# A change to a kernel

A Trainium2 kernel in raw Bass. Each change is traced through the code before it is run; then its result is given, and at the end why.

## The inputs

From the reference program:

~~~python
D_MODEL = 1024
BATCH = 1
SEQ = 512
DEPTH = 1
GROUP_HEADS = 4
HEAD_DIM = 64
GROUP_WIDTH = GROUP_HEADS * HEAD_DIM
N_GROUPS = 4
D_MIX = N_GROUPS * GROUP_WIDTH
IN_SIZES = (GROUP_WIDTH, GROUP_WIDTH, GROUP_WIDTH, GROUP_WIDTH, GROUP_HEADS, GROUP_HEADS, GROUP_WIDTH, GROUP_WIDTH, GROUP_WIDTH, GROUP_WIDTH, GROUP_WIDTH, GROUP_WIDTH, GROUP_WIDTH, GROUP_WIDTH, GROUP_WIDTH, GROUP_WIDTH)
N_IN = sum(IN_SIZES)
MLSTM_F_OFFSET = 4 * GROUP_WIDTH + GROUP_HEADS
MLSTM_CHUNK = 64
HGRN_CHUNK = 64
SCONV_WIDTH = 3
MOBA_BLOCK = 256
MOBA_TOPK = 3
MOBA_QCHUNK = 32
REL_BUCKETS = 32
REL_MAX_DIST = 128
N_MEM = 256
CROSS_HEADS = 4
CROSS_HEAD_DIM = 128
CROSS_WIDTH = CROSS_HEADS * CROSS_HEAD_DIM
D_FF = 2816
FFN_CONV_WIDTH = 3
RMS_EPS = 1e-6
NEG_BIG = -1e30
DEPTH_2 = 2
A_Q_HEADS = 8
A_KV_HEADS = 2
A_GROUP = A_Q_HEADS // A_KV_HEADS
A_WINDOW = 128
A_BLOCK = 128
B_HEADS = 8
GRID_W = 64
NA_KH = 8
NA_KW = 16
RET_HEADS = 8
RET_DK = D_MODEL // RET_HEADS
RET_CHUNK = 128
def setup_inputs(seed=0):
    out = dict(first_inputs(seed))
    for name, value in second_inputs(seed + 1).items():
        if name != "x":
            out[name + "_2"] = value
    return out
def setup_inputs(seed=0):
    import zlib
    import numpy as np
    out = dict(_drawn_inputs(seed))
    spreads = {}
    factors = {'mlstm_norm': 3.037,
     'hgrn_norm': 2.92,
     'ffn_conv_b': 8.0,
     'attn_norm_e_2': 8.0,
     'q_norm_a_2': 8.0,
     'k_norm_a_2': 8.0,
     'sink_a_2': 6.083,
     'q_norm_b_2': 8.0,
     'k_norm_b_2': 8.0,
     'rpb_b_2': 8.0,
     'ret_norm_o_2': 4.645,
     'ret_gn_o_2': 8.0,
     'mlp_norm_2': 3.254}
    for name, (base, spread) in spreads.items():
        noise = np.random.default_rng([zlib.crc32(name.encode()), seed]).standard_normal(out[name].shape)
        drawn = base * np.exp(spread * noise) if base else spread * noise
        out[name] = jnp.asarray(drawn.astype(out[name].dtype))
    for name, factor in factors.items():
        out[name] = (out[name] * factor).astype(out[name].dtype)
    return out
~~~

## The kernel

This version passes the check below. Parts that the changes do not touch are left out, as marked.

~~~python
from contextlib import ExitStack
import numpy as np
import concourse.bass as bass
from concourse import mybir
F32 = mybir.dt.float32
F32R = mybir.dt.float32r
U32 = mybir.dt.uint32
ALU = mybir.AluOpType
ACT = mybir.ActivationFunctionType
AX_X = mybir.AxisListType.X
AX_XY = mybir.AxisListType.XY
P = 128
D = 1024
KT = D // P
# ... lines 15 to 27 left out
FF1_PARTS = (8, 8, 6)
# ... lines 29 to 32 left out
RH = 8
KV_EARLY = 6
# ... lines 35 to 55 left out
FIRST = {}
_n = 0
for _name, _count in ORDER:
    FIRST[_name] = _n
    _n += _count
UNITS = _n
RING = 4
FILL_START, FILL_LEVELS, FILL_MLSTM = 3, (0, 1, 2, 3, 4, 5), 5
W_IN_P = 28
FIRST_BLOCKS = (22, 23, 24, 25, 20, 21, 26, 27)
# ... lines 66 to 123 left out
def build(nc, x_in, mem_in, w_in, par_in, con_in, moba_in, alibi_in, na_in, dist_in, out):
    with ExitStack() as ctx:
        def sb(name, shape, dt=F32):
            return ctx.enter_context(nc.sbuf_tensor(name, shape, dt))
        def sem(name):
            return ctx.enter_context(nc.semaphore(name))
        gemm_ps = ctx.enter_context(nc.psum_tensor("gemm_ps", [P, 2, N], F32))
        score_ps = ctx.enter_context(nc.psum_tensor("score_ps", [P, 2, N], F32))
        turn_ps = ctx.enter_context(nc.psum_tensor("turn_ps", [P, 2, N], F32))
        out_ps = ctx.enter_context(nc.psum_tensor("out_ps", [P, 2, N], F32))
# ... lines 134 to 142 stand in the diff
        y_r = nc.alloc_sbuf_tensor_at("y_r", [P, KT * N], F32R, offset=y_at)
# ... lines 144 to 150 stand in the diff
        tmp = sb("tmp", [P, 2, N])
        ARENA = 43 * N
        arena_at = nc.sbuf_base
        arena = sb("arena", [P, ARENA])
        arena_r = nc.alloc_sbuf_tensor_at("arena_r", [P, ARENA], F32R, offset=arena_at)
        def region(first, blocks, dt=F32):
            a = (arena if dt is F32 else arena_r)[:, first * N:(first + blocks) * N]
# ... lines 158 to 162 left out
        def p_(name, i, p0=0, p1=P):
            return par[p0:p1, PCOL[name] + i:PCOL[name] + i + 1]
# ... lines 165 to 202 left out
        def later_unit(i):
            return FIRST["in"] + 1 + len(FIRST_BLOCKS) + i
        def ret_unit(h):
            half = 0 if h in ODD_HEADS[0] else 1
            return FIRST[f"odd_in{half}"] + U_HEAD * (h - ODD_HEADS[half][0])
        def attention_items(kind):
            items = []
            if kind == "moba":
                for b in range(2):
                    for t in range(T):
                        for s in range(2):
                            nk = (t + 1) * P
                            r = slice(s * HD, (s + 1) * HD)
                            items.append(dict(
                                q=proj1[:, A_Q + b, t * P:(t + 1) * P], k=proj1[:, (A_V if s == 0 else A_K) + b, 0:nk], nk=nk,
                                bias=moba_bias[:, 2 * b + s, (3 - t) * P:4 * P], sink=None,
# ... lines 219 to 255 left out
            return items
        cross_q = region(4, 4)
# ... lines 258 to 264 left out
        square_sum = tmp[:, 0, :]
# ... lines 266 to 268 left out
        x_in_sem = [sem(f"x_in_{b}") for b in range(KT)]
        moba_table_in = sem("moba_table_in")
        memory_in = sem("memory_in")
# ... lines 272 to 278 stand in the diff
        emptied = sem("emptied")
        block_ready = sem("block_ready")
# ... lines 281 to 332 left out
        hidden_raw = sem("hidden_raw")
        head_done = sem("head_done")
        conv_ready = sem("conv_ready")
        out_done = sem("out_done")
        block = ctx.enter_context(nc.Block())
        def counter(eng):
            taken = {}
            def take(s, by=1):
                taken[s] = taken.get(s, 0) + by
                eng.wait_ge(s, taken[s])
            return take, taken
        @block.sync
        def _(sp):
            sp.dma_start(par[:], par_in).then_inc(inputs_in, 16)
            sp.dma_start(x[:, 0, :], x_in[:, 0, :]).then_inc(x_in_sem[0], 16)
            sp.dma_start(x[:, 1, :], x_in[:, 1, :]).then_inc(x_in_sem[1], 16)
            sp.dma_start(con[:, 0:2 * P], con_in[:, 0:2 * P]).then_inc(inputs_in, 16)
            sp.dma_start(raw[:, 0, :], w_in[0:P, :]).then_inc(unit_in[0], 16)
            for b in range(2, KT):
                sp.dma_start(x[:, b, :], x_in[:, b, :]).then_inc(x_in_sem[b], 16)
            for k in range(1, RING):
                sp.dma_start(raw[:, k, :], w_in[k * P:(k + 1) * P, :]).then_inc(unit_in[k], 16)
# ... lines 355 to 385 stand in the diff
            meetings, blocks_split = [0], [0]
            def meet():
# ... lines 388 to 391 left out
            def products(n, nkt, h, l, width, fresh=None, summing=False, start=0):
                o = gemm_ps[:, n % 2, 0:width]
                for kt in range(start, nkt):
# ... lines 395 to 403 stand in the diff
                if summing:
                    column_sum(KT - 1)
            def unit(n, h, l, nkt=KT, width=N):
                pe.wait_ge(unit_split, n + 1)
                if n >= 2:
                    pe.wait_ge(emptied, n - 1)
                products(n, nkt, h, l, width)
            def begun(n, first, end, h, l, fresh=True):
                pe.wait_ge(unit_split, n + 1)
                pe.wait_ge(emptied, n - 1)
                o = gemm_ps[:, n % 2, :]
                for kt in range(first, end):
# ... lines 416 to 424 stand in the diff
                    if n0 >= 2:
                        pe.wait_ge(emptied, n0 - 1)
# ... lines 427 to 443 stand in the diff
                pe.matmul(turn_ps[:, bank, 0:width], ones, sq[:, b % 2, 0:width], start=(b == 0),
                          stop=(b == KT - 1)).then_inc(square_used, 1)
            def units_summed(n0, h, l, nkt=KT, fresh=False):
                units(n0, KT, h, l, nkt, fresh=fresh)
                added_sum()
            def added_sum():
# ... lines 450 to 452 left out
                pe.matmul(turn_ps[:, 0, :], ones, sq[:, (KT - 1) % 2, :], start=False,
                          stop=True).then_inc(square_used, 2)
            def head_norm(nb):
                for b in range(nb):
                    take(square_ready)
                    w = CCOL["stat"] + NSTAT - 2 * b
                    pe.matmul(turn_ps[:, 0, :], con[:, w:w + P], sq[:, b % 2, :], start=(b == 0),
# ... lines 460 to 478 left out
            def attention(items, between=lambda i: None):
                groups0 = taken.get(group_used, 0)
                def scores(i, it):
                    if i >= 2:
                        take(exp_ready if it["bias"] is None else scores_used)
                    pe.matmul(score_ps[:, i % 2, 0:it["nk"]], it["q"], it["k"], start=True,
                              stop=True).then_inc(scores_ready, 1)
                def turned(i, it):
                    take(probs_ready)
                    for c in range(it["nk"] // P):
                        m = pe.transpose(turn_ps[:, i % 2, c * P:(c + 1) * P], y[:, i % 3, c * P:(c + 1) * P],
                                         ident)
                    m.then_inc(probs_turned, 1)
                def values(i, it):
                    take(probs_copied)
                    if it["first"] and it["group"] >= 2:
                        pe.wait_ge(group_used, groups0 + it["group"] - 1)
                    o = out_ps[it["rows"], it["group"] % 2, it["tile"] * P:(it["tile"] + 1) * P]
                    chunks = it["nk"] // P
                    for c in range(chunks):
                        m = pe.matmul(o, it["v"][c], y[:, 3 + i % 2, c * P:(c + 1) * P], start=(c == 0),
                                      stop=(c == chunks - 1))
                    m.then_inc(item_done, 1)
                n = len(items)
                for i in range(n + 3):
                    if i < n:
                        scores(i, items[i])
                    if 2 <= i < n + 2:
                        turned(i - 2, items[i - 2])
                    if i >= 3:
                        values(i - 3, items[i - 3])
                    between(i)
                take(exp_ready if items[0]["bias"] is None else scores_used, 2)
                if items[0]["bias"] is not None:
                    taken[exp_ready] = taken.get(exp_ready, 0) + n
                taken[group_used] = groups0 + items[-1]["group"] + 1
# ... lines 515 to 590 left out
            def retention(h, s):
# ... lines 592 to 605 left out
                if s == 0:
                    pe.wait_ge(emptied, ret_unit(h) + 4)
# ... lines 608 to 628 left out
                elif s == 4:
                    take(square_added)
                    pe.matmul(turn_ps[:, 0, :], ones, sq[:, 0, :], start=True, stop=True).then_inc(square_used, 1)
# ... lines 632 to 645 left out
            def early_memory(i):
                if i % 3 == 1 and i // 3 < KV_EARLY:
                    unit(memory_unit(i // 3), mem_h, mem_l, width=M)
            attention(attention_items("moba"), early_memory)
            meet()
            units(FIRST["mix"], KT, xh, xl)
            added_sum()
            for u in range(KV_EARLY, 8):
                unit(memory_unit(u), mem_h, mem_l, width=M)
            units(FIRST["cross_q"], 4, xh, xl, fresh=True, summing=True)
            meet()
            turn_values([cross_vf[:, b, :] for b in range(4)])
            attention(attention_items("cross"))
            meet()
            for n in range(FIRST["co"], FIRST["co"] + U_CO):
                pe.wait_ge(unit_split, n + 1)
                pe.wait_ge(emptied, n - 1)
# ... lines 663 to 671 stand in the diff
            units(FIRST["fup0"] + 1, 2 * FF1_PARTS[0] - 1, xh, xl)
            for p in (1, 2):
                units(FIRST[f"fup{p}"], 2 * FF1_PARTS[p], xh, xl)
                units(FIRST[f"fdown{p - 1}"], KT, *hidden[(p - 1) % 2], nkt=FF1_PARTS[p - 1], fresh=True)
            units_summed(FIRST["fdown2"], *hidden[0], nkt=FF1_PARTS[2], fresh=True)
            units(FIRST["even_in"], 6, xh, xl, fresh=True, summing=True)
            pe.wait_ge(emptied, FIRST["even_in"] + 6)
# ... lines 679 to 681 left out
            def neighbour_unit(i):
                if i % 3 == 1 and i // 3 < 12:
                    unit(FIRST["even_in"] + 6 + i // 3, xh, xl)
            attention(attention_items("window"), neighbour_unit)
# ... lines 686 to 730 left out
            units(FIRST["nup0"], 8, xh, xl, fresh=True)
            for p in (1, 2, 3):
                units(FIRST[f"nup{p}"], 8, xh, xl)
                units(FIRST[f"ndown{p - 1}"], KT, *hidden[(p - 1) % 2], fresh=True)
            units(FIRST["ndown3"], KT, *hidden[1], fresh=True)
            meet()
        @block.scalar
        def _(act):
# ... lines 739 to 744 left out
                act.wait_ge(at_dve, meetings[0])
            def step(ins):
# ... lines 747 to 752 stand in the diff
                        take(square_used)
                    act.activation(sq[:, b % 2, 0:width], src[b], ACT.Square).then_inc(square_ready, 1)
                take(square_used, min(2, nb))
            def prepare(src, gain, h, ready=None, added=False):
                base = taken.get(square_added, 0)
                act.activation(eps[:, 3:4], eps[:, 0:1], ACT.Sqrt)
                for b in range(KT):
                    high_and_square(src, gain, h, b, ready, base=base if added else None)
                if added:
                    taken[square_added] = base + KT - 2
                finish_norm(rstd[:, :])
            def high_and_square(src, gain, h, b, ready=None, width=N, base=None):
                if ready is not None:
                    ready(b)
                if h is not None:
                    act.activation(h[:, b, 0:width], src[:, b, 0:width], ACT.Copy,
                                   scale=p_(gain, b)).then_inc(high_made, 1)
                if b >= 2:
                    if base is None:
# ... lines 772 to 774 left out
                act.activation(sq[:, b % 2, 0:width], src[:, b, 0:width],
                               ACT.Square).then_inc(square_ready if base is None else square_made, 1)
            def finish_norm(dst, width=N, bank=0):
                take(square_used, 2)
# ... lines 779 to 785 stand in the diff
                               scale=1.0 / HD).then_inc(std_ready, 1)
            def copy_values(dst):
                for i, o in enumerate(dst):
                    take(turned_v)
# ... lines 790 to 796 stand in the diff
                    s, a = 8 * (i % 3), y[:, i % 3, 0:it["nk"]]
                    if it["sink"] is not None:
                        act.activation(small[:, s + 2:s + 3], it["sink"], ACT.Exp, bias=small[:, s:s + 1], scale=-1.0)
                    act.activation(a, score_ps[:, i % 2, 0:it["nk"]] if it["bias"] is None else a, ACT.Exp,
                                   bias=small[:, s:s + 1], accum_out=small[:, s + 1:s + 2]).then_inc(exp_ready, 1)
                def copies(i, it):
                    take(probs_turned)
                    if i >= 2:
                        act.wait_ge(item_done, items0 + i - 1)
                    act.activation(y[:, 3 + i % 2, 0:it["nk"]], turn_ps[:, i % 2, 0:it["nk"]],
                                   ACT.Identity).then_inc(probs_copied, 1)
                def outputs(i, it):
                    act.wait_ge(item_done, items0 + i + 1)
                    if whole:
                        act.activation(y[:, 5 + it["group"], :], out_ps[:, it["group"] % 2, :],
                                       ACT.Identity).then_inc(high_ready, 1)
                        return
                    o, a = xh[:, it["to"], :], out_ps[:, it["group"] % 2, :]
                    if it["turned"]:
                        o = o.rearrange("p (r c) -> p c r", r=8)
                        a = a.rearrange("p (c r) -> p c r", r=8)
                    act.activation(o, a, ACT.Identity).then_inc(high_ready, 1)
                n = len(items)
                for i in range(n + 4):
                    if i < n:
                        exps(i, items[i])
                    if 2 <= i < n + 2:
# ... lines 824 to 835 stand in the diff
                    filled[0] += 1
            def mlstm():
# ... lines 838 to 840 left out
                act.activation(gate_b[f, :], gate_a[f, :], ACT.Ln, bias=1.0).then_inc(gate_fun, 1)
# ... lines 842 to 859 left out
            def hgrn():
                first = [(FIRST["in"] + 1 + i, b) for i, b in enumerate(FIRST_BLOCKS)]
# ... lines 862 to 875 left out
                act.wait_ge(bias_added, len(first))
# ... lines 877 to 883 left out
                for b in range(2):
# ... lines 885 to 891 left out
                    if not b:
                        fill(FILL_START)
# ... lines 894 to 904 left out
                    for lev in range(len(LEVELS)):
# ... lines 906 to 911 stand in the diff
                take(weights_used)
# ... lines 913 to 917 left out
            def high(j):
                take(tile_weighted)
                act.activation(ret_w[0][:, j, :], tmp[:, j % 2, :], ACT.Copy).then_inc(weights_high, 1)
            def retention(h, s):
                if s == 0:
# ... lines 923 to 925 left out
                    for t in range(T):
                        m = act.activation(values_hl[0][:, t, :].rearrange("p (b c) -> p b c", c=P), a[:, t],
                                           ACT.Identity, bias=small[:, 8 + t:9 + t])
# ... lines 929 to 932 left out
                elif s == 3:
                    if h + 1 == RH:
                        act.activation(eps[:, 3:4], eps[:, 0:1], ACT.Sqrt)
                    high(3)
                    take(weights_used)
                    for c in range(2):
                        act.activation(sq[:, c, :], out_ps[:, c, :], ACT.Square).then_inc(square_made, 1)
                elif s == 4:
                    take(square_used)
                    take(square_added)
                    act.activation(rstd_r[:, :], turn_ps[:, 0, :], ACT.Sqrt, bias=eps[:, 1:2],
                                   scale=1.0 / G).then_inc(ret_std, 1)
                    if h + 1 < RH:
                        make_decay()
            def mlp(name, p):
                for b in range(FF2_PARTS[p]):
                    n = FIRST[f"{name}up{p}"] + b
# ... lines 950 to 963 stand in the diff
            meet()
# ... lines 965 to 968 left out
            for b in range(KT):
                high_and_square(mem_raw, "mem_norm", mem_h, b, width=M)
# ... lines 971 to 973 left out
            act.dma_start(arena[:, 8 * N:12 * N], moba_in).then_inc(moba_table_in, 16)
# ... lines 975 to 989 stand in the diff
            act.dma_start(arena[:, 23 * N:29 * N], alibi_in).then_inc(layer_tables_in, 16)
# ... lines 991 to 1001 stand in the diff
            meet()
# ... lines 1003 to 1010 stand in the diff
            step(act.activation(small[:, 16:32], par[:, PCOL["dec_f"]:PCOL["dec_f"] + 16], ACT.Abs))
            step(act.activation(small[:, 16:32], small[:, 16:32], ACT.Exp, scale=-1.0))
            act.activation(small[:, 32:48], small[:, 16:32], ACT.Ln, bias=1.0).then_inc(gate_fun, 1)
# ... lines 1014 to 1019 stand in the diff
                    if u >= 4:
                        act.wait_ge(emptied, ret_unit(h) + u + 1)
                        a = head_in[h % 2][:, u, :]
# ... lines 1023 to 1033 stand in the diff
            meet()
            act.wait_ge(out_done, 16 * KT)
        @block.vector
        def _(dve):
# ... lines 1038 to 1044 left out
            def done(ins, s=dve_step):
                ins.then_inc(s, 1)
# ... lines 1047 to 1052 stand in the diff
            def low(src, gain, h, l, b, s=rhs_ready, width=N):
# ... lines 1054 to 1061 stand in the diff
                stt(tmp[:, b % 2, :], y[:, b, :], p_(post, b), rstd[:, :], ALU.mult, ALU.mult)
                done(dve.tensor_tensor(x[:, b, :], x[:, b, :], tmp[:, b % 2, :], ALU.add), block_ready)
                if b:
                    low(x, pre, xh, xl, b - 1)
            def scaled(n, dst, s=None, rows=P, width=N, rs=None, factor=1.0, src=None):
                dve.wait_ge(unit_done, n + 1)
                a = gemm_ps[0:rows, n % 2, 0:width]
                r = (rstd if rs is None else rs)[0:rows, 0:width]
# ... lines 1070 to 1075 stand in the diff
            def head_norm(blocks, gains):
                head_rows()
# ... lines 1078 to 1081 left out
            def fill(count=1):
                for _ in range(count):
                    scaled(later_unit(filled[0]), proj1[:, LATER_BLOCKS[filled[0]], :])
# ... lines 1085 to 1095 left out
            def add_square(b):
                take(square_made)
                if b == 1:
                    done(dve.tensor_tensor(square_sum, sq[:, 0, :], sq[:, 1, :], ALU.add), square_added)
                elif 1 < b < KT - 1:
                    done(dve.tensor_tensor(square_sum, square_sum, sq[:, b % 2, :], ALU.add), square_added)
            def store(n0, first, squared=False):
                for b in range(KT):
                    store_one(n0, b, first)
                    if squared:
                        add_square(b)
            def store_one(n0, b, first):
                dve.wait_ge(unit_done, n0 + b + 1)
                ps = gemm_ps[:, (n0 + b) % 2, :]
                if first:
# ... lines 1111 to 1116 stand in the diff
                    done(dve.tensor_tensor(x[:, b, :], x[:, b, :], gemm_ps[:, (n0 + b) % 2, :], ALU.add), emptied)
# ... lines 1118 to 1123 stand in the diff
            def attention(items, between=lambda i: None, whole=False):
                def logits(i, it):
# ... lines 1126 to 1130 left out
                    if it["bias"] is None:
                        done(dve.tensor_reduce(top, ps, AX_X, ALU.max, negate=True), logits_ready)
                        return
                    done(dve.tensor_tensor_reduce(y[:, i % 3, 0:it["nk"]], ps, it["bias"], 1.0, LEAST, ALU.add,
                                                  ALU.max, small[:, s + 4:s + 5]), scores_used)
                    if it["sink"] is None:
# ... lines 1137 to 1226 left out
            def hgrn():
                lb = par[:, PCOL["hgrn_lb"]:PCOL["hgrn_lb"] + 2]
                a, e, r = small[:, 16:18], small[:, 18:20], small[:, 20:22]
                first = [(FIRST["in"] + 1 + i, proj1[:, b, :]) for i, b in enumerate(FIRST_BLOCKS)]
# ... lines 1231 to 1351 left out
            def low_values():
                take(values_high)
                a = turn_ps[:, :, :].rearrange("p b (t c) -> p t b c", c=P)
                for t in range(T):
                    vh, vl = (v[:, t, :].rearrange("p (b c) -> p b c", c=P) for v in values_hl)
                    stt(vl, a[:, t], small[:, 8 + t:9 + t], vh.bitcast(F32), ALU.add, ALU.subtract,
                        values_low if t == T - 1 else dve_step)
            def low_weights(j):
                take(weights_high)
                done(dve.tensor_tensor(ret_w[1][:, j, :], tmp[:, j % 2, :], ret_w[0][:, j, :].bitcast(F32),
                                       ALU.subtract), weights_ready)
            def mlp(name, p):
                h, l = hidden[p % 2]
                def low_part(b):
                    take(hidden_raw)
                    done(dve.tensor_tensor(l[:, b, :], sq[:, b % 2, :], h[:, b, :].bitcast(F32), ALU.subtract),
                         rhs_ready)
                for b in range(FF2_PARTS[p]):
# ... lines 1370 to 1375 stand in the diff
            def gated():
                for u in padded:
                    done(dve.memset(u[:, 0:2], 0.0))
                b = 0
                for p in range(len(FF1_PARTS)):
                    for i in range(FF1_PARTS[p]):
                        n, t, u = FIRST[f"fup{p}"] + 2 * i, tmp[:, b % 2, :], padded[b % 2]
                        scaled(n, u[:, 2:N + 2])
                        convolve(t, u, [p_("ffn_conv_w", 22 * k + b) for k in range(3)], conv_ready)
# ... lines 1385 to 1390 stand in the diff
                    if p:
                        store(FIRST[f"fdown{p - 1}"], p == 1)
                store(FIRST["fdown2"], False, squared=True)
            dve.memset(eps[:, 0:1], RMS_EPS)
            dve.memset(eps[:, 1:2], GN_EPS)
            dve.wait_ge(inputs_in, 32)
# ... lines 1397 to 1403 stand in the diff
            mlstm()
# ... lines 1405 to 1408 left out
            inverse(mem_rstd)
# ... lines 1410 to 1415 left out
            def memory_scaled(u):
                o = cross_k if u < 4 else cross_vf
                scaled(memory_unit(u), o[:, u % 4, :], width=M, rs=mem_rstd)
            def split_mixer(i):
                if i % 3 == 2 and i // 3 < 6:
                    b = i // 3
                    to, src = ((0, M_O), (1, M_O + 1), (2, C_H), (3, C_H + 1), (6, H_G), (7, H_G + 1))[b]
                    split(proj1[:, src, :], xh[:, to, :], xl[:, to, :])
            def beside(i):
                split_mixer(i)
                if i % 3 == 1 and i // 3 < KV_EARLY:
                    memory_scaled(i // 3)
            attention(attention_items("moba"), beside)
            meet()
            store(FIRST["mix"], True, squared=True)
            inverse()
            for b in range(KT):
                if b < 8 - KV_EARLY:
# ... lines 1434 to 1440 stand in the diff
            attention(attention_items("cross"))
            meet()
            for i in range(U_CO):
                n = FIRST["co"] + i
# ... lines 1445 to 1463 stand in the diff
            sinks = par[:, PCOL["sink"]:PCOL["sink"] + 8]
            done(dve.tensor_scalar(sinks, sinks, -1.0, None, ALU.mult))
            head_norm([proj2[:, E_AQ + b, :] for b in range(5)], [p_("qa", 0)] * 4 + [p_("ka", 0)])
# ... lines 1467 to 1469 left out
            def neighbour_unit(i):
                if i % 3 == 1 and i // 3 < 12:
                    b = 6 + i // 3
                    scaled(FIRST["even_in"] + b, proj2[:, b, :].rearrange("p (c r) -> p r c", r=8),
                           src=lambda a: a.rearrange("p (r c) -> p r c", r=8))
            attention(attention_items("window"), neighbour_unit, whole=True)
            meet()
            for b in range(4):
                split(y[:, 5 + b, :], xh[:, b, :], xl[:, b, :])
            head_norm([proj2[:, E_BQ + b, :] for b in range(8)], [p_("qb", 0)] * 4 + [p_("kb", 0)] * 4)
            for b in range(4):
                part_heads(proj2[:, E_BK + b, :], proj2[:, E_BV + b, :])
            meet()
# ... lines 1483 to 1495 stand in the diff
            done(dve.tensor_tensor(small[:, 48:64], small[:, 16:32], small[:, 32:48], ALU.subtract))
            dve.wait_ge(distances_in, 16)
            decay_argument(0)
            for h in range(RH):
                for u in range(U_HEAD):
                    scaled(ret_unit(h) + u, head_in[h % 2][:, u, :])
                    if u == 4:
                        take(keys_high)
                        done(dve.tensor_tensor(ret_qk[1], head_in[h % 2][:, 0:2, :], ret_qk[0].bitcast(F32),
                                               ALU.subtract), keys_low)
                    if h:
                        retention(h - 1, u)
                if h == RH // 2:
                    add(FIRST["odd_out0"])
# ... lines 1510 to 1516 stand in the diff
                add(FIRST[f"ndown{p - 1}"])
            add(FIRST["ndown3"])
            meet()
def _blocks(w, nkt=KT, start=0):
    k, m = w.shape
    a = w[start * P:(start + nkt) * P].reshape(nkt, P, m // P, P).transpose(2, 1, 0, 3).reshape(m // P, P, nkt * P)
    return np.pad(a, ((0, 0), (0, 0), (0, KT * P - nkt * P)))
def _stream(inp):
# ... lines 1525 to 1527 left out
    cols = np.split(w, cuts[:-1], axis=1)
# ... lines 1529 to 1636 left out
~~~

## The check

Each version is built for the chip and then run in the instruction-level simulator with its race detector on. The run must end, and the outputs must be finite and agree with the reference within bounds. A version can fail by a data race, a semaphore race, a deadlock, NaN or inf, wrong values, a read of memory that it has not written, or a refusal by the build. The simulator fills memory that was never written with NaN and refuses most reads of bytes that still belong to an earlier tile. The race detector takes semaphore waits and drains, with what follows from them, as order. Queue order serves between TensorE's matmuls and transposes, except in the row-tile case below; on another engine it does not order a compute instruction's write after an earlier compute instruction's read, whatever the distance. It also counts as data races, when nothing orders them, two engines on one PSUM bank and 32-partition quadrant, reads included; two matmuls from different row tiles of one tiling mode into one bank and quadrant; and two Pool instructions in which different Q7 cores both read or both write the same 16 partitions, the cores being counted from each operand's start partition. A wait on an engine's compute instruction covers its earlier compute instructions. Most reads of SBUF or PSUM bytes last written under another tensor's name are refused, padding included.

## Change 1, to the kernel above

~~~diff
--- before.py
+++ after.py
@@ -134,9 +134,10 @@
         x = sb("x", [P, KT, N])
         xh = sb("xh", [P, KT, N], F32R)
         xl = sb("xl", [P, KT, N], F32R)
+        raw_at = nc.sbuf_base
         raw = sb("raw", [P, RING, KT * P])
-        wh = sb("wh", [P, 2, KT * P], F32R)
-        wl = sb("wl", [P, 2, KT * P], F32R)
+        wl = nc.alloc_sbuf_tensor_at("wl", [P, RING, KT * P], F32R, offset=raw_at)
+        wh = sb("wh", [P, RING, KT * P], F32R)
         y_at = nc.sbuf_base
         y_all = sb("y_all", [P, (KT + 1) * N])
         y = y_all[:, :].rearrange("p (b n) -> p b n", n=N)
@@ -144,7 +145,6 @@
         par = sb("par", [P, PARAMS])
         con = sb("con", [P, CONSTS])
         eps = sb("eps", [P, 4])
-        unity = sb("unity", [P, 2])
         small = sb("small", [P, 64])
         sq = sb("sq", [P, 2, N])
         rstd = sb("rstd", [P, N])
@@ -272,7 +272,6 @@
         layer_tables_in = sem("layer_tables_in")
         distances_in = sem("distances_in")
         unit_in = [sem(f"unit_in{k}") for k in range(RING)]
-        unity_set = sem("unity_set")
         high_split = sem("high_split")
         unit_split = sem("unit_split")
         unit_done = sem("unit_done")
@@ -355,31 +354,11 @@
             sp.dma_start(con[:, 2 * P:], con_in[:, 2 * P:]).then_inc(constants_in, 16)
             with sp.Fori(1, UNITS // RING) as i:
                 for k in range(RING):
-                    sp.wait_ge(unit_split, RING * i + (k + 1 - RING))
+                    sp.wait_ge(unit_done, RING * i + (k + 1 - RING))
                     sp.dma_start(raw[:, k, :], w_in[bass.ds((RING * i + k) * P, P), :]).then_inc(unit_in[k], 16)
             for n in range(UNITS // RING * RING, UNITS):
-                sp.wait_ge(unit_split, n + 1 - RING)
+                sp.wait_ge(unit_done, n + 1 - RING)
                 sp.dma_start(raw[:, n % RING, :], w_in[n * P:(n + 1) * P, :]).then_inc(unit_in[n % RING], 16)
-        @block.gpsimd
-        def _(pool):
-            def split(k, landed, done, high):
-                pool.wait_ge(unit_in[k], landed)
-                if done is not None:
-                    pool.wait_ge(unit_done, done)
-                pool.tensor_tensor(wh[:, k % 2, :], raw[:, k, :], unity[:, 0:1].broadcast_to([P, KT * P]),
-                                   ALU.mult).then_inc(high_split, 1)
-                pool.wait_ge(high_split, high)
-                pool.tensor_tensor(wl[:, k % 2, :], raw[:, k, :], wh[:, k % 2, :].bitcast(F32),
-                                   ALU.subtract).then_inc(unit_split, 1)
-            pool.memset(unity[:, :], 1.0).then_inc(unity_set, 1)
-            pool.wait_ge(unity_set, 1)
-            for n in range(RING):
-                split(n, 16, None if n < 2 else n - 1, n + 1)
-            with pool.Fori(1, UNITS // RING) as i:
-                for k in range(RING):
-                    split(k, 16 * i + 16, RING * i + k - 1, RING * i + k + 1)
-            for n in range(UNITS // RING * RING, UNITS):
-                split(n % RING, 16 * (n // RING + 1), n - 1, n + 1)
         @block.tensor
         def _(pe):
             take, taken = counter(pe)
@@ -395,9 +374,9 @@
                     if fresh is not None:
                         pe.wait_ge(rhs_ready, fresh + kt + 1)
                     w = slice(kt * P, (kt + 1) * P)
-                    pe.matmul(o, wh[:, n % 2, w], h[:, kt, 0:width], start=(kt == 0), stop=False)
-                    pe.matmul(o, wh[:, n % 2, w], l[:, kt, 0:width], start=False, stop=False)
-                    last = pe.matmul(o, wl[:, n % 2, w], h[:, kt, 0:width], start=False, stop=(kt == nkt - 1))
+                    pe.matmul(o, wh[:, n % RING, w], h[:, kt, 0:width], start=(kt == 0), stop=False)
+                    pe.matmul(o, wh[:, n % RING, w], l[:, kt, 0:width], start=False, stop=False)
+                    last = pe.matmul(o, wl[:, n % RING, w], h[:, kt, 0:width], start=False, stop=(kt == nkt - 1))
                     if summing and kt < KT - 1:
                         column_sum(kt)
                 last.then_inc(unit_done, 1)
@@ -416,9 +395,9 @@
                     if fresh:
                         pe.wait_ge(rhs_ready, blocks_split[0] + kt + 1)
                     w = slice(kt * P, (kt + 1) * P)
-                    pe.matmul(o, wh[:, n % 2, w], h[:, kt, :], start=(kt == 0), stop=False)
-                    pe.matmul(o, wh[:, n % 2, w], l[:, kt, :], start=False, stop=False)
-                    pe.matmul(o, wl[:, n % 2, w], h[:, kt, :], start=False, stop=False)
+                    pe.matmul(o, wh[:, n % RING, w], h[:, kt, :], start=(kt == 0), stop=False)
+                    pe.matmul(o, wh[:, n % RING, w], l[:, kt, :], start=False, stop=False)
+                    pe.matmul(o, wl[:, n % RING, w], h[:, kt, :], start=False, stop=False)
             def units(n0, count, h, l, nkt=KT, width=N, fresh=False, summing=False):
                 if fresh:
                     pe.wait_ge(unit_split, n0 + 1)
@@ -427,17 +406,18 @@
                     products(n0, nkt, h, l, width, blocks_split[0], summing)
                     blocks_split[0] += nkt
                     n0, count = n0 + 1, count - 1
-                first, pairs = n0, count // 2
-                if first < 2:
+                first = n0
+                while first < 2:
                     unit(first, h, l, nkt, width)
-                    first, pairs = first + 1, (count - 1) // 2
-                if pairs:
-                    with pe.Fori(0, pairs) as i:
-                        for n in (first, first + 1):
-                            pe.wait_ge(unit_split, 2 * i + (n + 1))
-                            pe.wait_ge(emptied, 2 * i + (n - 1))
+                    first += 1
+                rounds = (n0 + count - first) // RING
+                if rounds:
+                    with pe.Fori(0, rounds) as i:
+                        for n in range(first, first + RING):
+                            pe.wait_ge(unit_split, RING * i + (n + 1))
+                            pe.wait_ge(emptied, RING * i + (n - 1))
                             products(n, nkt, h, l, width)
-                for n in range(first + 2 * pairs, n0 + count):
+                for n in range(first + RING * rounds, n0 + count):
                     unit(n, h, l, nkt, width)
             def column_sum(b, width=N, bank=0):
                 take(square_ready)
@@ -663,9 +643,9 @@
                 for i, o in enumerate((score_ps[:, n % 2, :], gemm_ps[:, n % 2, :])):
                     for kt in range(4):
                         w = slice((4 * i + kt) * P, (4 * i + kt + 1) * P)
-                        pe.matmul(o, wh[:, n % 2, w], xh[:, kt, :], start=(kt == 0), stop=False)
-                        pe.matmul(o, wh[:, n % 2, w], xl[:, kt, :], start=False, stop=False)
-                        last = pe.matmul(o, wl[:, n % 2, w], xh[:, kt, :], start=False, stop=(kt == 3))
+                        pe.matmul(o, wh[:, n % RING, w], xh[:, kt, :], start=(kt == 0), stop=False)
+                        pe.matmul(o, wh[:, n % RING, w], xl[:, kt, :], start=False, stop=False)
+                        last = pe.matmul(o, wl[:, n % RING, w], xh[:, kt, :], start=False, stop=(kt == 3))
                 last.then_inc(unit_done, 1)
             added_sum()
             units(FIRST["fup0"], 1, xh, xl, fresh=True, summing=True)
@@ -747,6 +727,15 @@
                 steps[0] += 1
                 ins.then_inc(act_step, 1)
                 act.wait_ge(act_step, steps[0])
+            raised = [0]
+            def raise_to(n):
+                while raised[0] <= min(n, UNITS - 1):
+                    k = raised[0]
+                    act.wait_ge(unit_in[k % RING], 16 * (k // RING + 1))
+                    if k >= RING:
+                        act.wait_ge(unit_done, k + 1 - RING)
+                    act.activation(wh[:, k % RING, :], raw[:, k % RING, :], ACT.Copy).then_inc(high_split, 1)
+                    raised[0] += 1
             def squares(src, nb, width=N):
                 for b in range(nb):
                     if b >= 2:
@@ -779,7 +768,16 @@
                 act.activation(dst, turn_ps[:, bank, 0:width], ACT.Sqrt, bias=eps[:, 0:1],
                                scale=1.0 / D).then_inc(std_ready, 1)
             def stored(n0):
-                return lambda b: act.wait_ge(emptied, n0 + b + 1)
+                def ready(b):
+                    act.wait_ge(emptied, n0 + b + 1)
+                    raise_to(n0 + b + 3)
+                return ready
+            def added_to(n0, count):
+                def ready(b):
+                    take(block_ready)
+                    if b < count:
+                        raise_to(n0 + b)
+                return ready
             def head_norm(src):
                 squares(src, len(src))
                 act.activation(roots, turn_ps[:, 0, :], ACT.Sqrt, bias=eps[:, 0:1],
@@ -790,7 +788,7 @@
                     w = o.shape[1] * P
                     act.activation(o, turn_ps[:, i % 2, 0:w].rearrange("p (t c) -> p t c", c=P),
                                    ACT.Identity).then_inc(copied_v, 1)
-            def attention(items, whole=False):
+            def attention(items, whole=False, between=lambda i: None):
                 items0 = taken.get(item_done, 0)
                 def exps(i, it):
                     take(logits_ready)
@@ -824,12 +822,19 @@
                         copies(i - 2, items[i - 2])
                     if i >= 4 and items[i - 4]["last"]:
                         outputs(i - 4, items[i - 4])
+                    between(i)
                 taken[item_done] = items0 + n
+            def beside(n0, count):
+                def between(i):
+                    if i % 3 == 2 and i // 3 < count:
+                        raise_to(n0 + i // 3 + 3)
+                return between
             filled = [0]
             def add_bias(n, b):
                 act.wait_ge(emptied, n + 1)
                 act.activation(proj1[:, b, :], proj1[:, b, :], ACT.Identity,
                                bias=p_("b_in", b)).then_inc(bias_added, 1)
+                raise_to(n + 3)
             def fill(count=1):
                 for _ in range(count):
                     add_bias(later_unit(filled[0]), LATER_BLOCKS[filled[0]])
@@ -906,6 +911,7 @@
                         if lev:
                             take(gate_arg)
                             act.activation(edge[:, 2, :], edge[:, 3, :], ACT.Exp).then_inc(gate_fun, 1)
+                            raise_to(later_unit(FILL_START + len(FILL_LEVELS) * b + lev - 1) + 3)
                         if lev - 2 in FILL_LEVELS:
                             fill()
                     fill(sum(lev in FILL_LEVELS for lev in (5, 6)))
@@ -950,14 +956,29 @@
                     act.wait_ge(emptied, n + 1)
                     step(act.activation(sq[:, b % 2, :], tmp[:, b % 2, :], ACT.Square))
                     act.activation(hidden[p % 2][0][:, b, :], sq[:, b % 2, :], ACT.Copy).then_inc(hidden_raw, 1)
+                    raise_to(n + 3)
+            def raise_past(name):
+                for n in range(FIRST[name], FIRST[name] + KT):
+                    raise_to(n + 3)
             def gated():
-                for b in range(sum(FF1_PARTS)):
-                    take(conv_ready)
-                    act.activation(sq[:, b % 2, :], tmp[:, b % 2, :], ACT.Silu,
-                                   bias=p_("ffn_conv_b", b)).then_inc(hidden_raw, 1)
+                b = 0
+                for p in range(len(FF1_PARTS)):
+                    for i in range(FF1_PARTS[p]):
+                        take(conv_ready)
+                        act.activation(sq[:, b % 2, :], tmp[:, b % 2, :], ACT.Silu,
+                                       bias=p_("ffn_conv_b", b)).then_inc(hidden_raw, 1)
+                        raise_to(FIRST[f"fup{p}"] + 2 * i + 4)
+                        b += 1
+                    if p:
+                        raise_past(f"fdown{p - 1}")
             act.wait_ge(inputs_in, 32)
             meet()
-            prepare(x, "norm_mix_pre", xh, lambda b: act.wait_ge(x_in_sem[b], 16))
+            def loaded(b):
+                act.wait_ge(x_in_sem[b], 16)
+                if b == 2:
+                    raise_to(0)
+            prepare(x, "norm_mix_pre", xh, loaded)
+            raise_to(3)
             act.wait_ge(emptied, FIRST["in"] + 1)
             act.activation(gates[0:HD, :], gates[0:HD, :], ACT.Identity, bias=p_("b_gates", 0, 0, HD))
             hgrn()
@@ -975,15 +996,19 @@
             meet()
             copy_values([values1[:, :, b * P:(b + 1) * P] for b in range(2)])
             act.drain().then_inc(values_free, 1)
-            attention(attention_items("moba"))
+            attention(attention_items("moba"), between=beside(FIRST["memory0"], KV_EARLY))
             meet()
             prepare(y, None, None, stored(FIRST["mix"]), added=True)
-            prepare(x, "norm_cross_pre", xh, lambda b: take(block_ready))
+            prepare(x, "norm_cross_pre", xh, added_to(FIRST["memory1"] + 3, 2))
+            raise_to(FIRST["co"] + 2)
             meet()
             copy_values([cross_v[:, :, b * P:(b + 1) * P] for b in range(4)])
             attention(attention_items("cross"))
             meet()
-            prepare(y, None, None, lambda b: act.wait_ge(emptied, FIRST["co"] + b // 2 + 1), added=True)
+            def crossed(b):
+                act.wait_ge(emptied, FIRST["co"] + b // 2 + 1)
+                raise_to(FIRST["co"] + b // 2 + 3)
+            prepare(y, None, None, crossed, added=True)
             prepare(x, "norm_ffn_pre", xh, lambda b: take(block_ready))
             gated()
             act.wait_ge(emptied, FIRST["fdown1"] + KT)
@@ -991,11 +1016,12 @@
             act.dma_start(na_all, na_in).then_inc(layer_tables_in, 16)
             prepare(y, None, None, stored(FIRST["fdown2"]), added=True)
             prepare(x, "attn_norm_e_2", xh, lambda b: take(block_ready))
+            raise_to(FIRST["even_in"] + 8)
             copy_values([values_a])
             act.drain().then_inc(values_free, 1)
             take(proj_raw)
             head_norm([proj2[:, E_AQ + b, :] for b in range(5)])
-            attention(attention_items("window"), whole=True)
+            attention(attention_items("window"), whole=True, between=beside(FIRST["even_in"] + 6, 12))
             meet()
             copy_values([values_b[:, :, b * P:(b + 1) * P] for b in range(4)])
             head_norm([proj2[:, E_BQ + b, :] for b in range(8)])
@@ -1003,8 +1029,10 @@
             attention(attention_items("neighbour"))
             meet()
             prepare(x, "mlp0", mh, stored(FIRST["even_out"]), added=True)
-            for p in range(4):
+            mlp("m", 0)
+            for p in (1, 2, 3):
                 mlp("m", p)
+                raise_past(f"mdown{p - 1}")
             act.wait_ge(emptied, FIRST["mdown2"] + KT)
             prepare(x, "ret_norm_o_2", xh, stored(FIRST["mdown3"]), added=True)
             act.dma_start(dist, dist_in).then_inc(distances_in, 16)
@@ -1014,6 +1042,7 @@
             make_decay()
             for h in range(RH):
                 for u in range(U_HEAD):
+                    raise_to(ret_unit(h) + u + 3)
                     if u == 4:
                         act.wait_ge(emptied, ret_unit(h) + 2)
                         act.activation(ret_qk[0], head_in[h % 2][:, 0:2, :], ACT.Copy).then_inc(keys_high, 1)
@@ -1023,11 +1052,15 @@
                         act.activation(a, a, ACT.Silu).then_inc(proj_ready, 1)
                     if h:
                         retention(h - 1, u)
+                if h == RH // 2:
+                    raise_past("odd_out0")
             for s in range(U_HEAD):
                 retention(RH - 1, s)
             prepare(x, "mlp1", xh, stored(FIRST["odd_out1"]), added=True)
-            for p in range(4):
+            mlp("n", 0)
+            for p in (1, 2, 3):
                 mlp("n", p)
+                raise_past(f"ndown{p - 1}")
             for b in range(KT):
                 act.wait_ge(emptied, FIRST["ndown3"] + b + 1)
                 act.dma_start(out[:, b, :], x[:, b, :]).then_inc(out_done, 16)
@@ -1047,6 +1080,14 @@
                 take(s)
             def stt(o, a, scalar, b, op0, op1, s=dve_step):
                 done(dve.scalar_tensor_tensor(out=o, in0=a, scalar=scalar, in1=b, op0=op0, op1=op1), s)
+            lowered = [0]
+            def lower_to(n):
+                while lowered[0] <= min(n, UNITS - 1):
+                    k = lowered[0]
+                    dve.wait_ge(high_split, k + 1)
+                    done(dve.tensor_tensor(wl[:, k % RING, :], raw[:, k % RING, :],
+                                           wh[:, k % RING, :].bitcast(F32), ALU.subtract), unit_split)
+                    lowered[0] += 1
             def split(a, h, l, s=dve_step):
                 done(dve.tensor_copy(h, a))
                 done(dve.tensor_tensor(l, a, h.bitcast(F32), ALU.subtract), s)
@@ -1054,8 +1095,10 @@
                 take(high_made)
                 stt(l[:, b, 0:width], src[:, b, 0:width], p_(gain, b), h[:, b, 0:width].bitcast(F32), ALU.mult,
                     ALU.subtract, s)
-            def inverse(a=None):
+            def inverse(a=None, ahead=None):
                 a = rstd[:, :] if a is None else a
+                if ahead is not None:
+                    lower_to(ahead)
                 take(std_ready)
                 done(dve.reciprocal(a, a))
             def add_normed(post, pre, b):
@@ -1070,6 +1113,7 @@
                 if src is not None:
                     a, r = src(a), src(r)
                 stt(dst, a, factor, r, ALU.mult, ALU.mult, emptied)
+                lower_to(n + 2)
             def head_rows():
                 take(std_ready)
                 done(dve.reciprocal(roots, roots), rows_ready)
@@ -1111,6 +1155,7 @@
                     done(dve.tensor_copy(y[:, b, :], ps), emptied)
                 else:
                     done(dve.tensor_tensor(y[:, b, :], y[:, b, :], ps, ALU.add), emptied)
+                lower_to(n0 + b + 2)
             def add(n0, gain=None, h=None, l=None):
                 for b in range(KT):
                     dve.wait_ge(unit_done, n0 + b + 1)
@@ -1118,6 +1163,7 @@
                     if gain:
                         low(x, gain, h, l, b)
                         add_square(b)
+                    lower_to(n0 + b + 2)
             def part_heads(k, other):
                 done(dve.tensor_scalar(other, k, c_("half", 2)[:, 0:1], None, ALU.mult))
                 done(dve.tensor_scalar(k, k, c_("half", 2)[:, 1:2], None, ALU.mult), keys_ready)
@@ -1370,6 +1416,7 @@
                     n = FIRST[f"{name}up{p}"] + b
                     dve.wait_ge(unit_done, n + 1)
                     stt(tmp[:, b % 2, :], gemm_ps[:, n % 2, :], 0.0, rstd[:, :], ALU.max, ALU.mult, emptied)
+                    lower_to(n + 2)
                     if b:
                         low_part(b - 1)
                 low_part(FF2_PARTS[p] - 1)
@@ -1385,6 +1432,7 @@
                         take(hidden_raw)
                         dve.wait_ge(unit_done, n + 2)
                         done(dve.tensor_tensor(t, sq[:, b % 2, :], gemm_ps[:, (n + 1) % 2, :], ALU.mult), emptied)
+                        lower_to(n + 3)
                         done(dve.tensor_tensor(t, t, rstd[:, :], ALU.mult))
                         split(t, hidden[p % 2][0][:, i, :], hidden[p % 2][1][:, i, :], rhs_ready)
                         b += 1
@@ -1397,7 +1445,9 @@
             meet()
             for b in range(KT):
                 low(x, "norm_mix_pre", xh, xl, b)
-            inverse()
+                if b == 1:
+                    lower_to(0)
+            inverse(ahead=1)
             scaled(FIRST["in"], gates[0:HD, :], rows=HD)
             hgrn()
             meet()
@@ -1434,7 +1484,7 @@
                     memory_scaled(KV_EARLY + b)
                 add_normed("norm_mix_post", "norm_cross_pre", b)
             low(x, "norm_cross_pre", xh, xl, KT - 1)
-            inverse()
+            inverse(ahead=FIRST["cross_q"] + 1)
             for b in range(4):
                 scaled(FIRST["cross_q"] + b, cross_q[:, b, :], factor=P ** -0.5)
             meet()
@@ -1445,19 +1495,20 @@
                 dve.wait_ge(unit_done, n + 1)
                 done(dve.tensor_copy(y[:, 2 * i, :], score_ps[:, n % 2, :]))
                 done(dve.tensor_copy(y[:, 2 * i + 1, :], gemm_ps[:, n % 2, :]), emptied)
+                lower_to(n + 2)
                 add_square(2 * i)
                 add_square(2 * i + 1)
             inverse()
             for b in range(KT):
                 add_normed("norm_cross_post", "norm_ffn_pre", b)
             low(x, "norm_ffn_pre", xh, xl, KT - 1)
-            inverse()
+            inverse(ahead=FIRST["fup0"] + 2)
             gated()
             inverse()
             for b in range(KT):
                 add_normed("norm_ffn_post", "attn_norm_e_2", b)
             low(x, "attn_norm_e_2", xh, xl, KT - 1)
-            inverse()
+            inverse(ahead=FIRST["even_in"] + 2)
             for b in range(6):
                 scaled(FIRST["even_in"] + b, proj2[:, b, :])
             done(dve.memset(eps[:, 2:3], 0.0), proj_raw)
@@ -1483,13 +1534,13 @@
             attention(attention_items("neighbour"))
             meet()
             add(FIRST["even_out"], "mlp0", mh, ml)
-            inverse()
+            inverse(ahead=FIRST["mup0"] + 2)
             mlp("m", 0)
             for p in (1, 2, 3):
                 mlp("m", p)
                 add(FIRST[f"mdown{p - 1}"])
             add(FIRST["mdown3"], "ret_norm_o_2", xh, xl)
-            inverse()
+            inverse(ahead=FIRST["odd_in0"] + 2)
             take(gate_fun)
             dec = par[:, PCOL["dec_f"]:PCOL["dec_f"] + 16]
             done(dve.tensor_scalar(small[:, 16:32], dec, 0.0, None, ALU.min))
@@ -1510,7 +1561,7 @@
             for s in range(U_HEAD):
                 retention(RH - 1, s)
             add(FIRST["odd_out1"], "mlp1", xh, xl)
-            inverse()
+            inverse(ahead=FIRST["nup0"] + 2)
             mlp("n", 0)
             for p in (1, 2, 3):
                 mlp("n", p)
~~~

### Trace

**1. The hunks in order.**
- Tensors: `raw_at` is taken; `wl` becomes a 4-slot F32R alias over `raw`; `wh` grows from 2 to 4 slots; `unity` and `unity_set` go.
- Sync: a reload of `raw` waits on `unit_done`, not `unit_split`.
- Pool: its whole block goes, with `high_split` and `unit_split` increments.
- PE: slots become `n % RING`; `units` loops by RING.
- ACT: `raise_to` writes `wh` and increments `high_split`. It is called from `loaded`, `stored`, `added_to`, `beside`, `add_bias`, `hgrn`, `mlp`, `gated`, `raise_past`, `crossed`, the head loop and, directly, at three other places.
- DVE: `lower_to` writes `wl` and increments `unit_split`. It is called from `scaled`, `store_one`, `add`, `mlp`, `gated`, the cross-output loop, `inverse(ahead=...)` and, at b = 1, the opening loop of `low` calls.

**2. Space and alias.** The old `wh` and `wl` took 2·4096 bytes each per partition. The new `wh` takes 16384 and `wl` adds nothing, so the sum falls by the 8 bytes of `unity`. Is a read made under a wrong name? Slot 0 is written by DMA as `raw`, read by ACT and DVE as `raw`, written by DVE as `wl`, read by PE as `wl`, then reloaded as `raw`. Each read matches the last writer's name. The subtract writes exactly over its own first input; the Trainium skill gives `tensor_tensor` no 2-port mode, so no half runs ahead of the other.

**3. Operand legality.** An ACT Copy into F32R already fills `xh`. Both DVE inputs are in SBUF at partition 0, so they share a quadrant. No PSUM is added.

**4. Slot reuse.** Removed with Pool are its waits on `unit_in`, `unit_done` and `high_split`. ACT has `act.wait_ge(unit_in[k % RING], 16 * (k // RING + 1))` and, from unit 4, `act.wait_ge(unit_done, k + 1 - RING)`. For k = 4 that is `unit_done` 1: unit 0 has finished reading slot 0 of `wh`. DVE's earlier read of that slot preceded `unit_split` 1, which PE awaited. Sync's reload of unit 4 waits for `unit_done` 1 too. Each of `high_split` and `unit_split` has a single incrementing engine, and reloads of one `unit_in[k]` are separated through `unit_done`. These orders hold.

**5. PE loop by fours.** With `first` a multiple of nothing in particular, `n % RING` for n in first..first+3 repeats every trip because the step is 4, and `n % 2` repeats as well. The waits `RING * i + (n + 1)` and `RING * i + (n - 1)` match. For `units(1, ...)`, unit 1 is taken by `while first < 2`, and `rounds = (n0 + count - first) // RING` counts the rest.

**6. First trips, deadlock question.** PE's first unit waits for `unit_split` 1 before its column sums. ACT calls `raise_to(0)` at b = 2, before it can need `square_used`. DVE calls `lower_to(0)` after b = 1, needing only two `high_made`. Then `raise_to(3)` serves `inverse(ahead=1)` and `lower_to(2)`. No circle forms here.

**7. The steady rule.** After emptying unit n DVE runs `lower_to(n + 2)`, needing `high_split` n+3. ACT raises n+3 after `emptied` n+1, so n+2 came from the previous unit. That raise needs only unit n-1 done.
- In `hgrn` the extra raise at level `lev` equals later index (3 + 6b + lev) plus 2, which is what DVE's fill of that later index would need. The place of DVE's fill against `gate_arg` is left out and stays undecided.
- In the attentions, ACT's raise at i = 3j+2 gives n0+j+3, one trip ahead of DVE's need at i = 3j+4.

**8. Middle trips.**
- Memory1: `added_to(FIRST["memory1"] + 3, 2)` raises after `block_ready`, which DVE gives before the second `memory_scaled`.
- Cross output: `raise_to(FIRST["co"] + 2)`, then `crossed` gives co+3 onwards.
- `gated`: ACT raises fup+2i+4, DVE lowers to fup+2i+3 after `hidden_raw`.
- `mlp("m", 1)`: the last unit raises mdown0+2, then `raise_past("mdown0")` goes on to mup2+2.
- `mdown3` is served by `stored(FIRST["mdown3"])`, which raises with every block.
- Heads: `raise_to(ret_unit(h) + u + 3)` comes first in each u, and `raise_past("odd_out0")` covers that projection.

**9. Last trips.** Let Z = `FIRST["ndown3"]`; PE runs `ndown2` and then `ndown3`, so Z = `FIRST["ndown2"]` + 8 and UNITS is at least Z + 8. On ACT the final calls are `mlp("n", 3)` and `raise_past("ndown2")`. The latter ends with n = Z - 1, so `raise_to(Z + 2)`, leaving `high_split` at Z + 3. What raises Z+3 to Z+7? The closing ACT loop holds only `act.wait_ge(emptied, FIRST["ndown3"] + b + 1)` and `act.dma_start(out[:, b, :], ...)`; after it stand `meet()` and the wait on `out_done`. Unlike `mdown3`, no `prepare` with `stored` follows.

**10. Following it.** DVE runs `add(FIRST["ndown3"])`.
- b = 0: `emptied` Z+1, `lower_to(Z + 2)` needs `high_split` Z+3, met.
- b = 1: `emptied` Z+2, `lower_to(Z + 3)`. The cap `min(n, UNITS - 1)` does not cut it, since Z+3 < Z+8. It waits for `high_split` Z+4, which nothing will give.

ACT stores blocks 0 and 1, then waits for `emptied` Z+3, which DVE can give only after this wait. PE finishes unit Z+2 and stops at `unit_split` Z+4. All three stop for ever, on every schedule.

**11. Forecast.** The ring reuse and aliasing appear ordered, and no earlier fault shows in the printed lines. The certain fault is the missing raise for the last five units of `ndown3`. The run should hang near its end, with DVE waiting on `high_split`, ACT on `emptied` and PE on `unit_split`.

Verdict before the run: it deadlocks (chance of passing: 3 in 100).

### Result

The version deadlocked.

~~~text
DeadlockException: Deadlock detected!
simulate(): machine quiescent with 6 timeline(s) still parked — deadlock:
  The program has branches, so an instruction said to be still to come may never run.
  Core 0: DVE is stuck at I-17870 (TensorTensor, kernel.py:1088): high_split (Sem118) is 334 and must be >= 335. Everything found on this core that adds to it has run; ACT I-12531 (Activation, kernel.py:737) is the last in program order.
  Core 0: SP is stuck at I-128 (DMACopy, kernel.py:361): unit_done (Sem120) is 334 and must be >= 335. PE I-9699 (Matmult, kernel.py:379) adds 1 on each pass of its loop, and PE is stuck in that loop at I-9727; 6 more instructions would add to it.
  Core 0: PL is stuck at I-17918 (EventSemaphore): barrier_Pool_Activation_PE_DVE_SP_gather (Sem96) is 0 and must be >= 4. SP I-17915 (Drain, just after kernel.py:361) would add 1, but comes 2 instructions after I-128, where SP is stuck; 3 more instructions would add to it.
  Core 0: PE is stuck at I-9727 (EventSemaphore, just before kernel.py:377): unit_split (Sem119) is 334 and must be >= 335. DVE I-17870 (TensorTensor, kernel.py:1088) would add 1, but DVE is stuck at it; 4 more instructions would add to it.
  Core 0: ACT is stuck at I-12537 (DMACopy, kernel.py:1066): emptied (Sem121) is 333 and must be >= 334. DVE I-17873 (TensorTensor, kernel.py:1162) would add 1, but comes 2 instructions after I-17870, where DVE is stuck; 5 more instructions would add to it.
~~~

## Trying a fix

Steps 9 and 10 found it. With Z = 331, DVE needs `high_split` 335 (Z + 4) but has 334; ACT awaits `emptied` 334, PE `unit_split` 335. The closing ACT loop must raise units Z + 3 onwards, as `stored` does for `mdown3`.

~~~diff
--- before.py
+++ after.py
@@ -1064,4 +1064,5 @@
             for b in range(KT):
                 act.wait_ge(emptied, FIRST["ndown3"] + b + 1)
+                raise_to(FIRST["ndown3"] + b + 3)
                 act.dma_start(out[:, b, :], x[:, b, :]).then_inc(out_done, 16)
             meet()
~~~

At block b, ACT raises Z + b + 3 once unit Z + b - 1 is done, which `emptied` Z + b + 1 implies; DVE's next `lower_to` then finds its count. The cap ends the raises at `UNITS - 1`. No space or semaphore is added. The earlier projections got past this point in the run, so the remaining risk is a race or wrong value. Chance of passing: 90 in 100.

The patched version passed the check.

The pass confirms that the five missing raises were the fault; the patched version was not run on a chip. It cures the fault and undoes no part of the change. It adds one order: for the first five blocks, ACT issues the store after waiting for a later unit's load and issuing its raise. No other printed place needs mending.

## Why change 1 failed

The deciding rule is in the code: a wait for a value that no increment reaches never ends. Before the change, the Pool loops split all units by themselves, so the final ACT loop needed only to wait and store. A chip would hang as well, as the Trainium skill says of unsatisfiable waits in "Debugging Trainium Hangs"; not run.

The trace in hindsight. The forecast was right, and by the real cause: steps 9 and 10 decided it, and they hold. Step 10 omits SP and PL, which the message also shows parked. In step 7, the raise in the attentions comes two trips of `i` before DVE's need, at 3j+2 against 3j+4, not "one trip ahead"; the order stands. The passing run settles that the ring reuse and the alias of `wl` over `raw` in steps 2 and 4 satisfy the checker. The doubt left open in step 7, where DVE's fill against `gate_arg` is in left-out lines, was settled already by the failing run, which went past it to the last projection. The trace named no second fault, and the passing run shows none.

To carry over. When one engine's free-running loop is replaced by calls scattered through other engines' work, count for each wait the increments that can come before it, down to the final units of the stream, where no later stage supplies the missing calls.
